# A change to a kernel

A Trainium2 kernel in Tile for eight cores. Each change is traced through the code before it is run; then its result is given, and at the end why.

## The inputs

From the reference program:

~~~python
D_MODEL = 2048
BATCH = 1
SEQ = 512
DEPTH = 1
CHUNK = 64
D_MIX = D_MODEL
SB_HEADS = 8
SB_HEAD_DIM = 128
SB_WIDTH = SB_HEADS * SB_HEAD_DIM
SB_BLOCK = 128
SG_GROUPS = 8
SG_WIDTH = D_MIX - SB_WIDTH
SG_GROUP_DIM = SG_WIDTH // SG_GROUPS
SG_BLOCK = 128
IN_WIDTH = 3 * SB_WIDTH + 2 * SG_WIDTH
PEER_HEADS = 8
PEER_N_KEYS = 128
PEER_N_EXPERTS = PEER_N_KEYS * PEER_N_KEYS
PEER_KEY_DIM = 128
PEER_TOPK = 16
PEER_TOKEN_BLOCK = 128
RMS_EPS = 1e-6
kernel_name = 'hybrid_stickbreak_gmlp_peer'
_drawn_inputs = setup_float32
def setup_float32(seed: int = 0) -> dict:
    key = jax.random.key(0)
    ks = jax.random.split(key, 16)
    f32 = jnp.float32
    nrm = lambda k, shape, scale: jax.random.normal(k, shape, f32) * scale
    gain = lambda k, shape: 1.0 + 0.02 * jax.random.normal(k, shape, f32)
    return {
        'x': jax.random.normal(ks[0], (BATCH, SEQ, D_MODEL), f32),
        'norm_mix': gain(ks[1], (DEPTH, D_MODEL)),
        'w_in': nrm(ks[2], (DEPTH, D_MODEL, IN_WIDTH), D_MODEL ** -0.5),
        'q_norm': gain(ks[3], (DEPTH, SB_HEAD_DIM)),
        'k_norm': gain(ks[4], (DEPTH, SB_HEAD_DIM)),
        'sg_norm': gain(ks[5], (DEPTH, SG_GROUPS, SG_GROUP_DIM)),
        'sg_w': nrm(ks[6], (DEPTH, SG_GROUPS, SG_BLOCK, SG_BLOCK), SG_BLOCK ** -0.5),
        'sg_b': 1.0 + 0.1 * jax.random.normal(ks[7], (DEPTH, SG_GROUPS, SG_BLOCK), f32),
        'out_norm_sb': gain(ks[8], (DEPTH, SB_WIDTH)),
        'out_norm_sg': gain(ks[9], (DEPTH, SG_WIDTH)),
        'w_out': nrm(ks[10], (DEPTH, D_MIX, D_MODEL), D_MIX ** -0.5),
        'norm_ffn': gain(ks[11], (DEPTH, D_MODEL)),
        'peer_w_query': nrm(ks[12], (DEPTH, D_MODEL, PEER_HEADS * 2 * PEER_KEY_DIM), D_MODEL ** -0.5),
        'peer_sub_keys': nrm(ks[13], (DEPTH, 2, PEER_N_KEYS, PEER_KEY_DIM), PEER_KEY_DIM ** -0.5),
        'peer_u': nrm(ks[14], (DEPTH, PEER_N_EXPERTS, D_MODEL), D_MODEL ** -0.5),
        'peer_v': nrm(ks[15], (DEPTH, PEER_N_EXPERTS, D_MODEL), PEER_HEADS ** -0.5),
    }
def setup_float32(seed=0):
    import zlib
    import numpy as np
    out = dict(_drawn_inputs(seed))
    spreads = {}
    factors = {'q_norm': 5.451,
     'k_norm': 5.368,
     'sg_norm': 4.2,
     'out_norm_sb': 3.449,
     'out_norm_sg': 3.451,
     'norm_ffn': 3.034}
    for name, (base, spread) in spreads.items():
        noise = np.random.default_rng([zlib.crc32(name.encode()), seed]).standard_normal(out[name].shape)
        drawn = base * np.exp(spread * noise) if base else spread * noise
        out[name] = __import__('jax').numpy.asarray(drawn.astype(out[name].dtype))
    for name, factor in factors.items():
        out[name] = (out[name] * factor).astype(out[name].dtype)
    return out
def setup_inputs():
    return {k: jnp.asarray(v).astype(jnp.bfloat16) for k, v in setup_float32(0).items()}
~~~

## The kernel

This version passes the check below. Parts that the changes do not touch are left out, as marked.

~~~python
from contextlib import ExitStack
import concourse.bass as bass
from concourse import mybir
from concourse.masks import make_identity
BF = mybir.dt.bfloat16
F32 = mybir.dt.float32
U32 = mybir.dt.uint32
AF = mybir.ActivationFunctionType
ALU = mybir.AluOpType
AX = mybir.AxisListType
GROUPS = [list(range(8))]
EPS = 1e-6
NEG = -3.0e38
KB = 1024
# ... lines 15 to 29 left out
def kernel(tc, ins, outs):
    nc = tc.nc
    out = outs[0]
    with ExitStack() as es:
        const = es.enter_context(tc.sbuf_pool(name="const", bufs=1))
        uvp = es.enter_context(tc.sbuf_pool(name="uvp", bufs=20))
        ph = es.enter_context(tc.sbuf_pool(name="ph", bufs=1))
# ... lines 37 to 45 left out
        def tpf(name):
            return pst.tile([128, 512], F32, name=name, tag="tp")
        def utp(name):
            return psu.tile([128, 1024], BF, name=name, tag="utp")
        def sm(shape, name, dt=F32):
            return small.tile(shape, dt, name=name, tag=name)
# ... lines 52 to 59 left out
        for c in range(4):
            w_c = ph.tile([128, 4, 640], BF, name=f"win{c}", offset=40 * KB + c * 5 * KB)
            win.append(w_c)
# ... lines 63 to 71 left out
        for s_ in (4, 3, 2):
            for c in range(4):
                load_w(c, s_)
# ... lines 75 to 87 left out
        def load_u(g, eng=None):
            us = uvp.tile([128, 2048], BF, name="us", tag="uv")
            (eng or nc.sync).dma_start(out=us[:], in_=ins["peer_u"][0, g * 128:(g + 1) * 128, :])
            return us
# ... lines 92 to 100 left out
        identf = const.tile([128, 128], F32, name="identf")
        make_identity(nc, identf[:])
        ones = const.tile([128, 128], BF, name="ones")
        nc.gpsimd.memset(ones[:], 1.0)
        onesf = const.tile([128, 128], F32, name="onesf")
        nc.gpsimd.memset(onesf[:], 1.0)
        negones = const.tile([128, 128], BF, name="negones")
        nc.gpsimd.memset(negones[:], -1.0)
        negtri = const.tile([128, 128], BF, name="negtri")
        nc.gpsimd.affine_select(out=negtri[:], in_=negones[:], pattern=[[-1, 128]], compare_op=ALU.is_ge,
                                fill=0.0, base=0, channel_multiplier=1)
# ... lines 112 to 114 left out
        nc.gpsimd.affine_select(out=maskneg[:], in_=zeros[:], pattern=[[1, 128]], compare_op=ALU.is_gt,
                                fill=-30000.0, base=0, channel_multiplier=-1)
# ... lines 117 to 119 left out
        nc.gpsimd.iota(iota[:], pattern=[[1, 128], [0, 16]], base=0, channel_multiplier=0,
                       allow_small_or_imprecise_dtypes=True)
        iota16 = const.tile([128, 16, 64], BF, name="iota16")
        nc.gpsimd.iota(iota16[:], pattern=[[1, 16], [0, 64]], base=0, channel_multiplier=0,
                       allow_small_or_imprecise_dtypes=True)
        nc.scalar.preload_act_table_set("natural_log_exp_and_others")
        def rstd_act(dst, src, scale):
            nc.scalar.activation(dst, src, AF.Ln, scale=scale, bias=eps[:, 0:1])
            nc.scalar.activation(dst, dst, AF.Exp, scale=-0.5)
# ... lines 129 to 131 left out
        def sumhilo(dst, allv, o=512, n=4):
            v = allv[:, :, o:o + 2 * n].rearrange("p r (h t) -> p t h r", h=2)
            nc.vector.tensor_reduce(out=dst, in_=v, axis=AX.XY, op=ALU.add)
        wP = tpf("wP")
        for _ in range(7):
# ... lines 137 to 141 left out
        ssx = sm([128, 16], "ssx")
        rsx = sm([128, 4], "rsx")
        junk = ph.tile([128, 512], BF, name="junk", offset=20 * KB)
        junk2 = ph.tile([128, 512], BF, name="junk2", offset=22 * KB)
        hT = ph.tile([128, 16, 512], BF, name="hT", offset=24 * KB)
        qP = big("qP")
        kP = big("kP")
        def xtr(c):
            for t in range(4):
                acc = ssx[:, c * 4 + t:c * 4 + t + 1]
                if t % 2 == 0:
                    nc.vector.scalar_tensor_tensor(out=junk2[:], in0=xt[c][:, t, :], scalar=1.0, in1=xt[c][:, t, :],
                                                   op0=ALU.mult, op1=ALU.mult, accum_out=acc)
                else:
                    nc.scalar.activation(junk[:], xt[c][:, t, :], AF.Square, accum_out=acc)
            for e in range(2):
# ... lines 158 to 162 left out
                for k in range(2):
                    kt = c * 4 + e * 2 + k
                    if e == 0:
                        nc.vector.tensor_scalar(out=hT[:, kt, :], in0=tp[:, k * 512:(k + 1) * 512],
                                                scalar1=gmix[:, kt:kt + 1], scalar2=None, op0=ALU.mult)
                    else:
                        nc.scalar.activation(hT[:, kt, :], tp[:, k * 512:(k + 1) * 512], AF.Copy,
                                             scale=gmix[:, kt:kt + 1])
        def xmm(c, s_, p):
            for k in range(4):
                kt = c * 4 + k
                nc.tensor.matmul(p[:], win[c][:, k, s_ * 128:(s_ + 1) * 128], hT[:, kt, :], start=kt == 0, stop=kt == 15)
# ... lines 175 to 180 left out
        nc.vector.tensor_reduce(out=rsx[:], in_=ssx[:].rearrange("p (c t) -> p t c", c=4), axis=AX.X, op=ALU.add)
        rstd_act(rsx[:], rsx[:], 1.0 / 2048)
        def bcast_rows(dst, col, n, pool, name):
            p = tpf(name + "P")
            for t in range(n):
                dg = pool(f"{name}dg{t}")
                nc.vector.tensor_scalar(out=dg[:], in0=identf[:], scalar1=col[:, t:t + 1], scalar2=None, op0=ALU.mult)
                nc.tensor.matmul(p[:, t * 128:(t + 1) * 128], onesf[:], dg[:], start=True, stop=True)
            nc.vector.tensor_copy(dst, p[:, 0:n * 128])
# ... lines 190 to 192 left out
        ust = [load_u(0), load_u(1)]
        for h in (1, 0):
            w = uvp.tile([128, 8, 256], BF, name="wo", tag="uv")
            nc.sync.dma_start(out=w[:], in_=ins["w_out"][0, h * 1024:(h + 1) * 1024, :].rearrange("(k p) c -> p k c", p=128))
            wo.insert(0, w)
        for h in range(2):
# ... lines 199 to 205 stand in the diff
            for _ in range(n):
                i = fills[0]
                if i >= 32:
                    break
                fills[0] += 1
                g, hf = i // 2, i % 2
                if hf == 0:
                    ut.append(uvp.tile([128, 16, 128], BF, name="ut", tag="uv"))
                if extra and i % 3 == 2:
                    tp = psb.tile([128, 1024], BF, name=f"ut{g}{hf}", tag="big")
                else:
                    tp = utp(f"ut{g}{hf}")
                for k in range(8):
                    kt = hf * 8 + k
                    nc.tensor.transpose(tp[:, k * 128:(k + 1) * 128], ust[g][:, kt * 128:(kt + 1) * 128], ident[:])
                got.append((tp, ut[g][:, hf * 8:(hf + 1) * 8, :].rearrange("p k e -> p (k e)"), hf))
            return got
        def fill_cp(got, engs):
            for (tp, dst, hf), e in zip(got, engs):
                if e == "A":
                    nc.scalar.copy(dst, tp[:])
                else:
                    nc.vector.tensor_copy(dst, tp[:])
        def fill(engs, extra=False):
            for e in engs:
                fill_cp(fill_mm(1, extra), e)
        def wcol(kt, s, n=1):
            return win[kt // 4][:, kt % 4, s * 128:(s + n) * 128]
        with tc.sbuf_pool(name="att", bufs=1) as att:
            def projT(s_, name):
                p = big(name)
                for kt in range(16):
                    nc.tensor.matmul(p[:], wcol(kt, s_), hT[:, kt, :], start=kt == 0, stop=kt == 15)
                return p
            def projt(s_, name, ts=(0, 1, 2, 3), p=None):
                p = p or big(name)
                for t in ts:
                    for kt in range(16):
                        nc.tensor.matmul(p[:, t * 128:(t + 1) * 128], hT[:, kt, t * 128:(t + 1) * 128], wcol(kt, s_),
                                         start=kt == 0, stop=kt == 15)
                return p
            rbx = ph.tile([128, 512], F32, name="rbx", offset=17 * KB)
            bcast_rows(rbx[:], rsx, 4, lambda nm: att.tile([128, 128], F32, name=nm, tag="dgx", bufs=4), "rbx")
            gpq = utp("gpq")
            nc.tensor.transpose(gpq[:, 0:2], prowq[0:2, :], ident[0:2, 0:2])
            gP = projt(4, "gP", (0, 1))
            qx = ph.tile([128, 512], F32, name="qx", offset=12 * KB)
            kx = ph.tile([128, 512], F32, name="kx", offset=14 * KB)
            qsq = att.tile([128, 512], BF, name="qsq")
            ksq = att.tile([128, 512], BF, name="ksq")
            nc.vector.tensor_tensor(out=qx[:], in0=qP[:], in1=rbx[:], op=ALU.mult)
            nc.scalar.activation(qsq[:], qx[:], AF.Square)
            nc.vector.tensor_tensor(out=kx[:], in0=kP[:], in1=rbx[:], op=ALU.mult)
# ... lines 259 to 261 left out
            nc.vector.tensor_scalar(out=gqk[:, 0:1], in0=gqk[:, 0:1], scalar1=128.0 ** -0.5, scalar2=None, op0=ALU.mult)
            qms = tpf("qms")
            nc.tensor.matmul(qms[:], ones[:], qsq[:], start=True, stop=True)
            projt(4, "gP", (2,), gP)
            kms = psu.tile([128, 512], F32, name="kms", tag="utp")
            nc.tensor.matmul(kms[:], ones[:], ksq[:], start=True, stop=True)
            projt(4, "gP", (3,), gP)
            def qk2(qx_, ms, gain, name):
                rs = att.tile([128, 512], F32, name="qkrs", bufs=2)
                rstd_act(rs[:], ms[:], 1.0 / 128)
                dst = att.tile([128, 512], F32, name=name + "n")
                nc.vector.scalar_tensor_tensor(out=dst[:], in0=qx_[:], scalar=gain, in1=rs[:],
                                               op0=ALU.mult, op1=ALU.mult)
# ... lines 275 to 281 stand in the diff
            zv = [z0[:, 0:512], z13[:, 0:384], z2[:, 0:256], z13[:, 384:512]]
            grp = [(z13, 512), (z0, 512), (z2, 256)]
            for j in (3, 1, 0, 2):
# ... lines 285 to 291 stand in the diff
            nc.tensor.transpose(gp2[:, 128:256], sgw[:], ident[:])
            nc.tensor.transpose(gp2[:, 256:384], skey[:, 0, :], ident[:])
            nc.tensor.transpose(gp2[:, 384:512], skey[:, 1, :], ident[:])
# ... lines 295 to 301 stand in the diff
            def nabs(i):
                z_, n = grp[i]
                ab[i] = ph.tile([128, n], F32, name=f"ab{i}", offset=i * 2 * KB)
                nc.scalar.activation(ab[i][:], z_[:, 0:n], AF.Abs)
                nc.scalar.activation(ab[i][:], ab[i][:], AF.Exp, scale=-1.0)
                nc.scalar.activation(ab[i][:], ab[i][:], AF.Ln, bias=1.0)
            def softp(i):
                z_, n = grp[i]
                f = ph.tile([128, n], F32, name=f"sp{i}", offset=6 * KB + i * 2 * KB)
                nc.vector.scalar_tensor_tensor(out=f[:], in0=z_[:, 0:n], scalar=0.0, in1=ab[i][:],
                                               op0=ALU.max, op1=ALU.add)
                sph[i] = att.tile([128, n], BF, name=f"sph{i}")
                spl[i] = att.tile([128, n], BF, name=f"spl{i}")
                nc.vector.tensor_copy(sph[i][:], f[:])
# ... lines 316 to 375 stand in the diff
                                           in1=bB[:, 0:128].unsqueeze(1).to_broadcast([128, 4, 128]),
                                           op0=ALU.mult, op1=ALU.add)
            nc.vector.tensor_tensor(out=ysg[:], in0=ysg[:], in1=uT[:], op=ALU.mult)
            def pay_y(src, gain, name):
                pay = att.tile([128, 520], BF, name=name + "pay")
                sq = att.tile([128, 512], BF, name=name + "ysq")
                if name == "sg":
                    nc.gpsimd.tensor_tensor(out=sq[:], in0=src, in1=src, op=ALU.mult)
                else:
                    nc.scalar.activation(sq[:], src, AF.Square)
                nc.vector.tensor_scalar(out=pay[:, 0:512], in0=src, scalar1=gain, scalar2=None, op0=ALU.mult)
                return pay, sq
            def pay_ss(pay, sq, name):
                sp = tpf(name + "ss")
                for t in range(4):
# ... lines 391 to 401 stand in the diff
            ysg_all = ph.tile([128, 8, 520], BF, name="sgall", offset=60 * KB)
# ... lines 403 to 413 stand in the diff
                rstd_act(rs[:], rs[:], 1.0 / 1024)
                return rs
            rs_sg = ystat(ysg_all, "rssg")
            xP = []
            x1t = ph.tile([128, 4, 256], F32, name="x1t", offset=24 * KB)
            for t in range(4):
                p = big(f"xP{t}")
                xP.append(p)
                for r in range(8):
                    nc.tensor.matmul(p[:, 0:256], ysg_all[:, r, t * 128:(t + 1) * 128], wo[1][:, r, :],
# ... lines 424 to 429 stand in the diff
            xgs = [None] * 4
            def x1_mm(t):
                p = xP[t]
                for r in range(8):
                    nc.tensor.matmul(p[:, 256:512], ysb_all[:, r, t * 128:(t + 1) * 128], wo[0][:, r, :],
                                     start=r == 0, stop=r == 7)
            def x1_el(t):
                x1f = ph.tile([128, 256], F32, name=f"x1f{t}", offset=28 * KB + t * KB)
                nc.vector.scalar_tensor_tensor(out=x1f[:], in0=xP[t][:, 256:512], scalar=rs_sb[:, t:t + 1],
                                               in1=x1t[:, t, :], op0=ALU.mult, op1=ALU.add)
                xg = ph.tile([128, 256], BF, name=f"xg{t}", offset=32 * KB + t * 512)
                nc.vector.tensor_tensor(out=xg[:], in0=x1f[:], in1=bB[:, 128:384], op=ALU.mult)
                xgs[t] = xg
                jk = ph.tile([128, 256], BF, name=f"jk{t}", offset=34 * KB + t * 512)
                nc.scalar.activation(jk[:], x1f[:], AF.Square, accum_out=ss2[:, t:t + 1])
                nc.scalar.copy(x1[:, t, :], x1f[:])
            h2p = [tpb("h2p0"), utp("h2p1")]
            h2pay = []
            def x1_tr(t):
                hf, i = t // 2, t % 2
                for j in range(2):
                    nc.tensor.transpose(h2p[hf][:, j * 256 + i * 128:j * 256 + (i + 1) * 128],
                                        xgs[t][:, j * 128:(j + 1) * 128], ident[:])
            def x1_pay(hf):
                pay = ph.tile([128, 516], BF, name=f"h2pay{hf}", offset=36 * KB + hf * 2 * KB)
                hilo(pay, ss2[:, 2 * hf:2 * hf + 2], 512, 2)
                nc.vector.tensor_copy(pay[:, 0:512], h2p[hf][:, 0:512])
                h2pay.append(pay)
# ... lines 458 to 471 left out
            h2 = [ph.tile([128, 8, 516], BF, name=f"h2{hf}", offset=hf * 8256) for hf in range(2)]
            with tc.collective(replica_groups=GROUPS, shared_outs=[h[:] for h in h2], sems=2) as cc:
                inc = [cc.remote_dma_broadcast_einops(h2[hf][:], h2pay[hf][:], remote_sem=cc.sems[hf],
                                                      repeat="R p f -> S p R f") for hf in range(2)]
                for hf in range(2):
                    cc.wait_inc(cc.sems[hf], inc[hf], acquire=[h2[hf][:]])
            fill("VAVAV", True)
        kts = [(r, j) for r in range(8) for j in range(2)]
        h2s = ph.tile([128, 16, 512], BF, name="h2s", offset=60 * KB)
        with tc.sbuf_pool(name="gb", bufs=1) as gb:
            qa = [big("qa0"), big("qa1")]
            rs2 = sm([128, 4], "rs2")
            def h2stat(hf):
                hs = slice(2 * hf, 2 * hf + 2)
                sumhilo(rs2[:, hs], h2[hf], 512, 2)
                rstd_act(rs2[:, hs], rs2[:, hs], 1.0 / 2048)
                rb = gb.tile([128, 256], BF, name=f"rb{hf}")
                return hs, rb
            def qmm(hf, m):
                for i, (r, j) in enumerate(kts):
                    nc.tensor.matmul(qa[m][:, hf * 256:(hf + 1) * 256], wq[(2 * r + j) // 8][:, (2 * r + j) % 8, m * 128:(m + 1) * 128],
# ... lines 493 to 499 stand in the diff
            qlo = [ph.tile([128, 512], BF, name=f"qlo{m}", offset=58 * KB + m * KB) for m in range(2)]
            qsq = [ph.tile([128, 512], BF, name=f"qsq{m}", offset=21 * KB + m * KB) for m in range(2)]
# ... lines 502 to 535 stand in the diff
            sP = [big("s1P"), big("s2P")]
            def score(m):
                for t in range(4):
# ... lines 539 to 560 stand in the diff
                for t in range(4):
                    s_in = sP[m][:, t * 128:(t + 1) * 128]
                    wk = gb.tile([128, 128], F32, name="wk", bufs=2)
                    nc.vector.max(out=tv[:, m, t, 0:8], in_=s_in)
                    nc.vector.match_replace(out=wk[:], in_to_replace=tv[:, m, t, 0:8], in_values=s_in, imm_value=NEG)
# ... lines 566 to 568 left out
            tib = gb.tile([128, 2, 64], BF, name="tib")
            nc.vector.tensor_copy(tib[:], ti[:].rearrange("p m t k -> p m (t k)"))
            cand = ph.tile([128, 4, 16, 16], F32, name="cand", offset=16896)
            nc.vector.tensor_tensor(out=cand[:], in0=tv[:, 0, :, :].unsqueeze(3).to_broadcast([128, 4, 16, 16]),
                                    in1=tv[:, 1, :, :].unsqueeze(2).to_broadcast([128, 4, 16, 16]), op=ALU.add)
            cv = gb.tile([128, 4, 16], F32, name="cv")
            ci = gb.tile([128, 4, 16], U32, name="ci")
            for t in range(4):
                c_in = cand[:, t, :, :].rearrange("p a b -> p (a b)")
                wk2 = gb.tile([128, 256], F32, name="wk2", bufs=2)
# ... lines 579 to 582 left out
                nc.vector.max_index(out=ci[:, t, 8:16], in_max=cv[:, t, 8:16], in_values=wk2[:])
            trip = gb.tile([128, 3, 64], BF, name="trip")
            gd = gb.tile([128, 4, 16], F32, name="gd")
            nc.vector.tensor_tensor(out=sc[:], in0=sc[:], in1=rs2[:], op=ALU.mult)
            nc.vector.tensor_tensor(out=gd[:], in0=cv[:], in1=cv[:, :, 0:1].to_broadcast([128, 4, 16]), op=ALU.subtract)
# ... lines 588 to 594 stand in the diff
            nc.vector.tensor_tensor(out=trip[:, 2, :].rearrange("p (t k) -> p t k", t=4), in0=gd[:],
                                    in1=gz[:].unsqueeze(2).to_broadcast([128, 4, 16]), op=ALU.mult)
            ab2 = gb.tile([128, 2, 64], U32, name="ab2")
            civ = ci[:].rearrange("p t k -> p (t k)")
            nc.vector.tensor_scalar(out=ab2[:, 0, :], in0=civ, scalar1=4, scalar2=None, op0=ALU.logical_shift_right)
            nc.vector.tensor_scalar(out=ab2[:, 1, :], in0=civ, scalar1=15, scalar2=None, op0=ALU.bitwise_and)
            abb = gb.tile([128, 2, 64], BF, name="abb")
            nc.vector.tensor_copy(abb[:], ab2[:])
            for m in range(2):
                eq = gb.tile([128, 16, 64], BF, name="eq")
                nc.vector.tensor_tensor(out=eq[:], in0=iota16[:],
                                        in1=abb[:, m, :].unsqueeze(1).to_broadcast([128, 16, 64]), op=ALU.is_equal)
                eqv = eq[:].rearrange("p a (t k) -> p t k a", t=4)
                pr_ = ph.tile([128, 4, 16, 16], BF, name=f"pr{m}", offset=56 * KB + m * 2 * KB)
                nc.vector.tensor_tensor(out=pr_[:], in0=eqv,
                                        in1=tib[:, m, :].rearrange("p (t a) -> p t a", t=4).unsqueeze(2).to_broadcast([128, 4, 16, 16]),
                                        op=ALU.mult)
                with nc.allow_low_precision("integers below 128 are exact in bf16"):
                    nc.vector.tensor_reduce(out=trip[:, m, :].rearrange("p (t k) -> p t k", t=4), in_=pr_[:],
                                            axis=AX.X, op=ALU.add)
            src = gb.tile([16, 8, 3, 64], BF, name="src")
            for q0, qn_ in ((0, 2), (2, 1)):
                tr = tpb(f"tr{q0}")
                for q in range(q0, q0 + qn_):
                    for t in range(4):
                        o = (q - q0) * 512 + t * 128
                        nc.tensor.transpose(tr[0:16, o:o + 128], trip[:, q, t * 16:(t + 1) * 16], ident[:])
# ... lines 622 to 628 stand in the diff
                                                     src[:].rearrange("p s q t -> p s (q t)"),
                                                     remote_sem=cc.sems[0], rearrange="R k S t -> S (R k) t")
                cc.wait_inc(cc.sems[0], inc, acquire=[rec[:]])
            gs = ph.tile([128, 128, 64], BF, name="gs", offset=40 * KB)
            for c in range(4):
                oh2 = gb.tile([128, 128, 16], BF, name="oh2", bufs=2)
                oh1 = gb.tile([128, 128, 16], BF, name="oh1", bufs=2)
                tsl = slice(c * 16, (c + 1) * 16)
                nc.vector.tensor_tensor(out=oh2[:], in0=iota[:],
                                        in1=rec[:, 1, tsl].unsqueeze(1).to_broadcast([128, 128, 16]), op=ALU.is_equal)
                nc.vector.tensor_tensor(out=oh1[:], in0=iota[:],
                                        in1=rec[:, 0, tsl].unsqueeze(1).to_broadcast([128, 128, 16]), op=ALU.is_equal)
                nc.vector.tensor_tensor(out=oh1[:], in0=oh1[:],
                                        in1=rec[:, 2, tsl].unsqueeze(1).to_broadcast([128, 128, 16]), op=ALU.mult)
                def gchunk(b, c=c, oh1=oh1, oh2=oh2):
# ... lines 644 to 650 left out
                    nc.scalar.copy(dst, srcv)
                ustage(6 + c, [(4 * b, lambda b=b: gchunk(b)) for b in range(4)])
            grec = ph.tile([128, 8, 16, 64], BF, name="grec", offset=0)
            with tc.collective(replica_groups=GROUPS, shared_outs=[grec[:]], sems=1) as cc:
                inc = cc.remote_dma_broadcast_einops(
                    grec[:].rearrange("p r g t -> p r (g t)"),
                    gs[:].rearrange("p (s g) t -> p s (g t)", s=8),
                    remote_sem=cc.sems[0], rearrange="R p S f -> S p R f")
                cc.wait_inc(cc.sems[0], inc, acquire=[grec[:]])
            for g in range(10, 16):
                ustage(g)
            vt = []
            for g in range(16):
                v_g = uvp.tile([128, 2048], BF, name="vt", tag="uv")
                nc.sync.dma_start(out=v_g[:], in_=ins["peer_v"][0, g * 128:(g + 1) * 128, :])
                vt.append(v_g)
            for g in range(16):
# ... lines 668 to 700 stand in the diff
                subs = []
                a = c0
                while a < c1:
                    n = min(512, c1 - a)
                    o = (a - c0) // 8
                    subs.append((a, n, o))
                    op = big(f"o{t}{a}")
                    for g in range(16):
                        nc.tensor.matmul(op[:, 0:n], act[:, g, t * 128:(t + 1) * 128], vt[g][:, a:a + n],
                                         start=g == 0, stop=g == 15)
                    f = n // 8
                    for i in range(n // 256):
                        b = a // 256 + i
                        ns = 256 // f
                        nc.vector.scalar_tensor_tensor(
                            out=part[:, ns * i:ns * (i + 1), o:o + f],
                            in0=x1[:, t, :].rearrange("p (s f) -> p s f", f=f),
# ... lines 718 to 731 stand in the diff
~~~

## The check

Each version is built for the chip and then run in the instruction-level simulator with its race detector on. The run must end, and the outputs must be finite and agree with the reference within bounds. A version can fail by a data race, a semaphore race, a deadlock, NaN or inf, wrong values, a read of memory that it has not written, or a refusal by the build. The simulator fills memory that was never written with NaN and refuses most reads of bytes that still belong to an earlier tile. Tile gives a tile its slot at its first write; tiles of one tag take their slots in the order in which the code first writes them, while other ready work may be reordered; a deadlock over slots is found when the kernel is built.

## Change 1, to the kernel above

~~~diff
--- before.py
+++ after.py
@@ -199,7 +199,7 @@
             w = uvp.tile([128, 8, 256], BF, name="wq", tag="uv")
             nc.sync.dma_start(out=w[:], in_=ins["peer_w_query"][0, h * 1024:(h + 1) * 1024, :].rearrange("(k p) c -> p k c", p=128))
             wq.append(w)
-        ust += [load_u(g) for g in range(2, 7)]
+        ust += [load_u(g) for g in range(2, 4)]
         fills = [0]
         def fill_mm(n, extra=False):
             got = []
@@ -275,7 +275,20 @@
                 return dst
             qn = qk2(qx, qms, gqk[:, 0:1], "q")
             kn = qk2(kx, kms, gqk[:, 1:2], "k")
-            fl = fill_mm(1)
+            vg = att.tile([128, 512], F32, name="vg")
+            for t in range(4):
+                nc.scalar.activation(vg[:, t * 128:(t + 1) * 128], gP[:, t * 128:(t + 1) * 128], AF.Gelu,
+                                     scale=rsx[:, t:t + 1])
+            nc.scalar.preload_act_table_set("natural_log_exp_and_others")
+            ssv = sm([128, 4], "ssv")
+            vsq = ph.tile([128, 512], F32, name="vsq", offset=22 * KB)
+            nc.vector.tensor_tensor(out=vsq[:], in0=vg[:], in1=vg[:], op=ALU.mult)
+            nc.vector.tensor_reduce(out=ssv[:], in_=vsq[:].rearrange("p (t c) -> p t c", t=4), axis=AX.X, op=ALU.add)
+            rsv = sm([128, 4], "rsv")
+            rstd_act(rsv[:], ssv[:], 1.0 / 128)
+            vb = att.tile([128, 4, 128], BF, name="vb")
+            nc.vector.tensor_tensor(out=vb[:], in0=vg[:].rearrange("p (t c) -> p t c", t=4),
+                                    in1=rsv[:].unsqueeze(2).to_broadcast([128, 4, 128]), op=ALU.mult)
             z0 = big("z0")
             z13 = big("z13")
             z2 = psu.tile([128, 512], F32, name="z2", tag="utp")
@@ -285,7 +298,6 @@
                 nc.tensor.matmul(zv[j], kn[:, j * 128:(j + 1) * 128], qn[:, j * 128:512], start=j != 1, stop=True,
                                  skip_group_check=j == 1)
                 nc.tensor.matmul(zv[j][:, 0:128], ident[:], maskneg[:], start=False, stop=True, skip_group_check=True)
-            fill_cp(fl, "V")
             uP = projT(3, "uP")
             gp2 = tpb("gp2")
             nc.tensor.transpose(gp2[:, 0:3], prows[0:3, :], ident[0:3, 0:3])
@@ -295,7 +307,7 @@
             bBp = psu.tile([128, 512], F32, name="bBp", tag="utp")
             nc.tensor.matmul(bBp[:, 0:128], ones[0:1, :], sgb[0:1, :], start=True, stop=True)
             nc.tensor.matmul(bBp[:, 128:384], ones[0:1, :], nfrow[0:1, :], start=True, stop=True)
-            vP = projt(2, "vP")
+            vP = projt(2, "vP", (0, 1))
             sph = [None] * 3
             spl = [None] * 3
             ab = [None] * 3
@@ -316,60 +328,25 @@
                 nc.vector.tensor_tensor(out=spl[i][:], in0=f[:], in1=sph[i][:], op=ALU.subtract)
             for i in range(3):
                 nabs(i)
-            vg = att.tile([128, 512], F32, name="vg")
-            for t in range(4):
-                nc.scalar.activation(vg[:, t * 128:(t + 1) * 128], gP[:, t * 128:(t + 1) * 128], AF.Gelu,
-                                     scale=rsx[:, t:t + 1])
             softp(0)
-            softp(1)
             us_ = ph.tile([128, 512], F32, name="us_", offset=20 * KB)
             nc.vector.tensor_tensor(out=us_[:], in0=uP[:], in1=rbx[:], op=ALU.mult)
             uT = att.tile([128, 512], BF, name="uT")
             nc.scalar.activation(uT[:], us_[:], AF.Gelu)
             nc.scalar.preload_act_table_set("natural_log_exp_and_others")
-            ssv = sm([128, 4], "ssv")
-            vsq = ph.tile([128, 512], F32, name="vsq", offset=22 * KB)
-            nc.vector.tensor_tensor(out=vsq[:], in0=vg[:], in1=vg[:], op=ALU.mult)
-            nc.vector.tensor_reduce(out=ssv[:], in_=vsq[:].rearrange("p (t c) -> p t c", t=4), axis=AX.X, op=ALU.add)
             gains = const.tile([128, 3], F32, name="gains")
             nc.vector.tensor_copy(gains[:], gp2[:, 0:3])
             sgwT = const.tile([128, 128], BF, name="sgwT")
             nc.vector.tensor_copy(sgwT[:], gp2[:, 128:256])
             nc.vector.memset(sgwT[64:128, 0:64], 0.0)
-            rsv = sm([128, 4], "rsv")
-            rstd_act(rsv[:], ssv[:], 1.0 / 128)
             skT = const.tile([128, 2, 128], BF, name="skT")
             nc.scalar.copy(skT[:].rearrange("p s n -> p (s n)"), gp2[:, 256:512])
             bB = const.tile([128, 384], F32, name="bB")
             nc.scalar.copy(bB[:], bBp[:, 0:384])
-            softp(2)
-            vb = att.tile([128, 4, 128], BF, name="vb")
-            nc.vector.tensor_tensor(out=vb[:], in0=vg[:].rearrange("p (t c) -> p t c", t=4),
-                                    in1=rsv[:].unsqueeze(2).to_broadcast([128, 4, 128]), op=ALU.mult)
-            hv = [[sph[1][:, 0:512], spl[1][:, 0:512]], [sph[0][:, 0:384], spl[0][:, 0:384]],
-                  [sph[2][:, 0:256], spl[2][:, 0:256]], [sph[0][:, 384:512], spl[0][:, 384:512]]]
-            wj = [None] * 4
-            def mass(j):
-                n = 512 - 128 * j
-                z_ = zv[j]
-                for jj in range(3, j, -1):
-                    for p in range(2):
-                        nc.tensor.matmul(z_[:, 128 * (jj - j):n], negones[:], hv[jj][p], start=False, stop=False,
-                                         skip_group_check=True)
-                for p in range(2):
-                    nc.tensor.matmul(z_[:, 0:n], negtri[:], hv[j][p], start=False, stop=p == 1, skip_group_check=True)
-                wj[j] = att.tile([128, n], BF, name=f"w{j}")
-                nc.scalar.activation(wj[j][:], z_[:, 0:n], AF.Exp)
-            vv = att.tile([128, 512], BF, name="vv")
-            for t in range(4):
-                nc.scalar.activation(vv[:, t * 128:(t + 1) * 128], vP[:, t * 128:(t + 1) * 128], AF.Copy,
-                                     scale=rsx[:, t:t + 1])
-            mass(3)
-            mass(2)
             mP = big("mP")
             for t in range(4):
                 nc.tensor.matmul(mP[:, t * 128:(t + 1) * 128], vb[:, t, :], sgwT[:], start=True, stop=True)
-            mass(1)
+            softp(1)
             ysg = att.tile([128, 512], F32, name="ysg")
             nc.vector.scalar_tensor_tensor(out=ysg[:].rearrange("p (t c) -> p t c", t=4),
                                            in0=mP[:].rearrange("p (t c) -> p t c", t=4), scalar=gains[:, 0:1],
@@ -391,11 +368,36 @@
                     nc.tensor.matmul(sp[:, t:t + 1], sq[:, t * 128:(t + 1) * 128], ones[:, 0:1], start=True, stop=True)
                 hilo(pay, sp[:, 0:4])
             pay_sg, sq_sg = pay_y(ysg[:], gains[:, 2:3], "sg")
+            projt(2, "vP", (2, 3), vP)
+            pay_ss(pay_sg, sq_sg, "sg")
+            softp(2)
+            hv = [[sph[1][:, 0:512], spl[1][:, 0:512]], [sph[0][:, 0:384], spl[0][:, 0:384]],
+                  [sph[2][:, 0:256], spl[2][:, 0:256]], [sph[0][:, 384:512], spl[0][:, 384:512]]]
+            wj = [None] * 4
+            def mass(j):
+                n = 512 - 128 * j
+                z_ = zv[j]
+                for jj in range(3, j, -1):
+                    for p in range(2):
+                        nc.tensor.matmul(z_[:, 128 * (jj - j):n], negones[:], hv[jj][p], start=False, stop=False,
+                                         skip_group_check=True)
+                for p in range(2):
+                    nc.tensor.matmul(z_[:, 0:n], negtri[:], hv[j][p], start=False, stop=p == 1, skip_group_check=True)
+                wj[j] = att.tile([128, n], BF, name=f"w{j}")
+                nc.scalar.activation(wj[j][:], z_[:, 0:n], AF.Exp)
+            mass(3)
+            mass(2)
+            vv = att.tile([128, 512], BF, name="vv")
+            for t in range(4):
+                nc.scalar.activation(vv[:, t * 128:(t + 1) * 128], vP[:, t * 128:(t + 1) * 128], AF.Copy,
+                                     scale=rsx[:, t:t + 1])
+            for g in range(4, 7):
+                ust.append(load_u(g, nc.scalar))
+            mass(1)
             mass(0)
             yP = big("yP")
             for j in range(4):
                 nc.tensor.matmul(yP[:, j * 128:512], vv[:, j * 128:(j + 1) * 128], wj[j][:], start=j == 0, stop=j == 3)
-            pay_ss(pay_sg, sq_sg, "sg")
             pay_sb, sq_sb = pay_y(yP[:], gains[:, 1:2], "sb")
             fl = fill_mm(2)
             pay_ss(pay_sb, sq_sb, "sb")
@@ -403,11 +405,9 @@
             ysb_all = ph.tile([128, 8, 520], BF, name="sball", offset=69 * KB)
             with tc.collective(replica_groups=GROUPS, shared_outs=[ysg_all[:], ysb_all[:]], sems=2) as cc:
                 i0 = cc.remote_dma_broadcast_einops(ysg_all[:], pay_sg[:], remote_sem=cc.sems[0], repeat="R p f -> S p R f")
+                cc.wait_inc(cc.sems[0], i0, acquire=[ysg_all[:]])
                 i1 = cc.remote_dma_broadcast_einops(ysb_all[:], pay_sb[:], remote_sem=cc.sems[1], repeat="R p f -> S p R f")
-                cc.wait_inc(cc.sems[0], i0, acquire=[ysg_all[:]])
                 cc.wait_inc(cc.sems[1], i1, acquire=[ysb_all[:]])
-            fill_cp(fl, "VA")
-            fill("VVAVA", True)
             def ystat(allv, name):
                 rs = sm([128, 4], name)
                 sumhilo(rs[:], allv)
@@ -424,6 +424,8 @@
                                      start=r == 0, stop=r == 7)
                 nc.vector.scalar_tensor_tensor(out=x1t[:, t, :], in0=p[:, 0:256], scalar=rs_sg[:, t:t + 1],
                                                in1=x_own[:, t, :], op0=ALU.mult, op1=ALU.add)
+            fill_cp(fl, "VA")
+            fill("VAV", True)
             rs_sb = ystat(ysb_all, "rssb")
             x1 = const.tile([128, 4, 256], BF, name="x1")
             ss2 = sm([128, 4], "ss2")
@@ -493,7 +495,8 @@
                                      h2[hf][:, r, j * 256:(j + 1) * 256], start=i == 0, stop=i == 15)
             def h2scale(hf, rb, r0, r1):
                 for r in range(r0, r1):
-                    nc.vector.tensor_tensor(out=h2s[:, 2 * r:2 * r + 2, hf * 256:(hf + 1) * 256],
+                    eng = nc.gpsimd if r >= 6 else nc.vector
+                    eng.tensor_tensor(out=h2s[:, 2 * r:2 * r + 2, hf * 256:(hf + 1) * 256],
                                             in0=h2[hf][:, r, 0:512].rearrange("p (j t) -> p j t", j=2),
                                             in1=rb[:].unsqueeze(1).to_broadcast([128, 2, 256]), op=ALU.mult)
             qhi = [ph.tile([128, 512], BF, name=f"qhi{m}", offset=56 * KB + m * KB) for m in range(2)]
@@ -502,34 +505,46 @@
             def qsplit(m):
                 nc.scalar.copy(qhi[m][:], qa[m][:])
                 nc.vector.tensor_tensor(out=qlo[m][:], in0=qa[m][:], in1=qhi[m][:], op=ALU.subtract)
-            def rbcast(hf, hs, rb):
-                return bcast_rows(rb[:], rs2[:, hs], 2,
-                                  lambda nm: gb.tile([128, 128], F32, name=nm, tag="dg2", bufs=4), f"rb{hf}")
+            def rb_mm(hf, hs):
+                p = tpf(f"rb{hf}P")
+                for t in range(2):
+                    dg = gb.tile([128, 128], F32, name=f"rb{hf}dg{t}", tag="dg2", bufs=4)
+                    nc.vector.tensor_scalar(out=dg[:], in0=identf[:], scalar1=rs2[:, 2 * hf + t:2 * hf + t + 1], scalar2=None,
+                                            op0=ALU.mult)
+                    nc.tensor.matmul(p[:, t * 128:(t + 1) * 128], onesf[:], dg[:], start=True, stop=True)
+                return p
             qmm(0, 0)
             hs0, rb0 = h2stat(0)
-            rbcast(0, hs0, rb0)
+            p0 = rb_mm(0, hs0)
+            nc.vector.tensor_copy(rb0[:], p0[:, 0:256])
             for g in range(7, 16):
                 ust.append(load_u(g, nc.scalar))
             qmm(0, 1)
-            h2scale(0, rb0, 0, 4)
+            h2scale(0, rb0, 6, 8)
+            h2scale(0, rb0, 0, 1)
             hs1, rb1 = h2stat(1)
-            rbcast(1, hs1, rb1)
-            h2scale(0, rb0, 4, 8)
+            h2scale(0, rb0, 1, 3)
+            p1 = rb_mm(1, hs1)
+            h2scale(0, rb0, 3, 6)
+            nc.vector.tensor_copy(rb1[:], p1[:, 0:256])
             qmm(1, 0)
-            h2scale(1, rb1, 0, 8)
+            h2scale(1, rb1, 6, 8)
+            h2scale(1, rb1, 0, 6)
             qsplit(0)
             qmm(1, 1)
             qsplit(1)
             for m in range(2):
                 nc.scalar.activation(qsq[m][:], qa[m][:], AF.Square)
             act = ph.tile([128, 16, 512], BF, name="act", offset=24 * KB)
-            def ustage(g, hooks=()):
+            def ustage(g, hooks=(), fin=True):
                 ap_ = big(f"a{g}")
                 for i in range(16):
                     for at, fn in hooks:
                         if at == i:
                             fn()
                     nc.tensor.matmul(ap_[:], ut[g][:, i, :], h2s[:, i, :], start=i == 0, stop=i == 15)
+                if not fin:
+                    return ap_
                 nc.scalar.activation(act[:, g, :], ap_[:], AF.Gelu)
             def fa():
                 fill("A")
@@ -539,22 +554,24 @@
                     for i, q_ in enumerate((qhi[m], qlo[m])):
                         nc.tensor.matmul(sP[m][:, t * 128:(t + 1) * 128], q_[:, t * 128:(t + 1) * 128], skT[:, m, :],
                                          start=i == 0, stop=i == 1)
-            score(0)
-            fill("A")
-            score(1)
             ssqP = tpf("ssqP")
-            for t in range(4):
-                for m in range(2):
-                    nc.tensor.matmul(ssqP[:, t:t + 1], qsq[m][:, t * 128:(t + 1) * 128], ones[:, 0:1],
-                                     start=m == 0, stop=m == 1)
             ssq = sm([128, 4], "ssq")
-            nc.scalar.copy(ssq[:], ssqP[:, 0:4])
+            def score1():
+                score(1)
+                for t in range(4):
+                    for m in range(2):
+                        nc.tensor.matmul(ssqP[:, t:t + 1], qsq[m][:, t * 128:(t + 1) * 128], ones[:, 0:1],
+                                         start=m == 0, stop=m == 1)
+                nc.scalar.copy(ssq[:], ssqP[:, 0:4])
+            fa()
+            a0 = ustage(0, ((3, lambda: score(0)), (8, score1), (13, fa)), False)
             sc = sm([128, 4], "sc")
             nc.vector.tensor_tensor(out=sc[:], in0=rs2[:], in1=rs2[:], op=ALU.mult)
             nc.vector.tensor_tensor(out=sc[:], in0=sc[:], in1=ssq[:, 0:4], op=ALU.mult)
             rstd_act(sc[:], sc[:], 1.0 / 256)
-            for g in range(3):
-                ustage(g, ((0, fa), (5, fa), (10, fa)))
+            nc.scalar.activation(act[:, 0, :], a0[:], AF.Gelu)
+            for g in range(1, 3):
+                ustage(g, ((0, fa), (4, fa), (8, fa), (12, fa)))
             tv = gb.tile([128, 2, 4, 16], F32, name="tv")
             ti = gb.tile([128, 2, 4, 16], U32, name="ti")
             for m in range(2):
@@ -588,7 +605,7 @@
             nc.vector.tensor_tensor(out=gd[:], in0=gd[:], in1=sc[:].unsqueeze(2).to_broadcast([128, 4, 16]), op=ALU.mult)
             nc.scalar.activation(gd[:], gd[:], AF.Exp)
             for g in range(3, 5):
-                ustage(g, ((0, fa), (5, fa), (10, fa)))
+                ustage(g, ((0, fa), (4, fa), (8, fa), (12, fa)))
             gz = sm([128, 4], "gz")
             nc.vector.tensor_reduce(out=gz[:], in_=gd[:], axis=AX.X, op=ALU.add)
             nc.vector.reciprocal(gz[:], gz[:])
@@ -622,7 +639,7 @@
                 for q in range(q0, q0 + qn_):
                     nc.vector.tensor_copy(src[:, :, q, :],
                                           tr[0:16, (q - q0) * 512:(q - q0 + 1) * 512].rearrange("p (s t) -> p s t", s=8))
-            ustage(5, ((0, fa), (5, fa), (10, fa)))
+            ustage(5, ((0, fa), (4, fa), (8, fa), (12, fa)))
             rec = gb.tile([128, 3, 64], BF, name="rec")
             with tc.collective(replica_groups=GROUPS, shared_outs=[rec[:]], sems=1) as cc:
                 inc = cc.remote_dma_broadcast_einops(rec[:].rearrange("p q t -> p (q t)"),
@@ -668,33 +685,26 @@
                 nc.vector.tensor_tensor(out=act[:, g, :].rearrange("p (r t) -> p r t", r=8),
                                         in0=act[:, g, :].rearrange("p (r t) -> p r t", r=8),
                                         in1=grec[:, :, g, :], op=ALU.mult)
-            pend = []
-            def finish_piece(n=1):
-                group = [pend.pop(0) for _ in range(n)]
-                rows = []
-                for t, c0, subs, w, base, rcv in group:
-                    oc = ph.tile([128, w], BF, name=f"oc{t}{c0}", offset=56 * KB + t * 512 + c0 // 4)
-                    with nc.allow_low_precision("summed in fp32, rounded once"):
-                        nc.vector.tensor_reduce(out=oc[:], in_=rcv[:].rearrange("p r f -> p f r"), axis=AX.X, op=ALU.add)
-                    rows.append((oc, ph.tile([128, 8, w], BF, name=f"orow{t}{c0}", offset=40 * KB + base)))
-                with tc.collective(replica_groups=GROUPS, shared_outs=[o[:] for _, o in rows], sems=n) as cc:
-                    inc = [cc.remote_dma_broadcast_einops(o[:], oc[:], remote_sem=sem, repeat="R p f -> S p R f")
-                           for (oc, o), sem in zip(rows, cc.sems)]
-                    for (oc, o), sem, i in zip(rows, cc.sems, inc):
-                        cc.wait_inc(sem, i, acquire=[o[:]])
-                for (t, c0, subs, w, base, rcv), (oc, orow) in zip(group, rows):
+            def comm(a2a=(), gather=()):
+                todo = [(rcv, part, dict(rearrange="R p S f -> S p R f")) for part, *_, rcv in a2a]
+                todo = [(o, oc, dict(repeat="R p f -> S p R f")) for _, oc, o in gather] + todo
+                with tc.collective(replica_groups=GROUPS, shared_outs=[d[:] for d, _, _ in todo], sems=len(todo)) as cc:
+                    inc = [cc.remote_dma_broadcast_einops(d[:], s_[:], remote_sem=sem, **kw)
+                           for (d, s_, kw), sem in zip(todo, cc.sems)]
+                    for (d, _, _), sem, i in zip(todo, cc.sems, inc):
+                        cc.wait_inc(sem, i, acquire=[d[:]])
+                for (part, t, c0, subs, w, base, rcv), oc, orow in gather:
                     for a, m, o in subs:
                         nc.sync.dma_start(
                             out=out[0, t * 128:(t + 1) * 128, a:a + m].rearrange("p (s f) -> p s f", s=8),
                             in_=orow[:, :, o:o + m // 8])
-            def send_pieces(ps_):
-                with tc.collective(replica_groups=GROUPS, shared_outs=[p[-1][:] for p in ps_], sems=len(ps_)) as cc:
-                    inc = [cc.remote_dma_broadcast_einops(p[-1][:], p[0][:], remote_sem=sem, rearrange="R p S f -> S p R f")
-                           for p, sem in zip(ps_, cc.sems)]
-                    for p, sem, i in zip(ps_, cc.sems, inc):
-                        cc.wait_inc(sem, i, acquire=[p[-1][:]])
-                pend.extend(p[1:] for p in ps_)
-            def piece(t, c0, c1, after=()):
+            def reduce(pc):
+                part, t, c0, subs, w, base, rcv = pc
+                oc = ph.tile([128, w], BF, name=f"oc{t}{c0}", offset=56 * KB + t * 512 + c0 // 4)
+                with nc.allow_low_precision("summed in fp32, rounded once"):
+                    nc.vector.tensor_reduce(out=oc[:], in_=rcv[:].rearrange("p r f -> p f r"), axis=AX.X, op=ALU.add)
+                return pc, oc, ph.tile([128, 8, w], BF, name=f"orow{t}{c0}", offset=40 * KB + base)
+            def piece(t, c0, c1, hook=None):
                 w = (c1 - c0) // 8
                 base = (t % 2) * 4 * KB + c0 * 2
                 part = ph.tile([128, 8, w], BF, name=f"part{t}{c0}", offset=base)
@@ -718,14 +728,21 @@
                             scalar=omask[:, 7 - b:8 - b],
                             in1=op[:, i * 256:(i + 1) * 256].rearrange("p (s f) -> p s f", f=f),
                             op0=ALU.mult, op1=ALU.add)
-                    if a in after:
-                        finish_piece()
+                    if hook and a == c0:
+                        hook()
                     a += n
                 rcv = ph.tile([128, 8, w], BF, name=f"rcv{t}{c0}", offset=8 * KB + base)
                 return (part, t, c0, subs, w, base, rcv)
-            send_pieces([piece(0, 0, 2048)])
-            send_pieces([piece(1, 0, 2048, (0,))])
-            send_pieces([piece(2, 0, 2048, (0,))])
-            send_pieces([piece(3, 0, 1024, (0,))])
-            send_pieces([piece(3, 1024, 1792, (1024,)), piece(3, 1792, 2048)])
-            finish_piece(2)
+            prev = piece(0, 0, 2048)
+            comm(a2a=[prev])
+            for t in (1, 2):
+                cur = piece(t, 0, 2048, lambda p=prev: comm(gather=[reduce(p)]))
+                comm(a2a=[cur])
+                prev = cur
+            cur = piece(3, 0, 1024, lambda: comm(gather=[reduce(prev)]))
+            comm(a2a=[cur])
+            red = []
+            p1 = piece(3, 1024, 1792, lambda: red.append(reduce(cur)))
+            p2 = piece(3, 1792, 2048)
+            comm(a2a=[p1, p2], gather=red)
+            comm(gather=[reduce(p1), reduce(p2)])
~~~

### Trace

1. Hunks in order.
 - `ust` preload shrinks from groups 2–6 to 2–3 (tag "uv", 20 slots).
 - `fill_mm(1)` before the z matmuls and its copy are dropped. The `vg`/`ssv`/`vsq`/`rsv`/`vb` chain moves ahead of `z0`.
 - `vP` is split into t = 0,1 and t = 2,3. `softp`, `mass`, `vv` and the sg payload are reordered. Groups 4–6 load from the scalar queue.
 - The first collective waits on sem 0 before the second send. The 2+5 fills become 2+3, after the xP loop.
 - `h2scale` uses GpSimd for r ≥ 6. `rbcast` becomes `rb_mm` plus a copy.
 - `score` and ssq move into the hooks of `ustage(0)`. Hooks elsewhere carry 4 fills.
 - The output tail is rewritten as `comm`, `reduce` and `piece(hook)`.

2. Do the fills still cover 32 halves?
 - `fill_mm(2)`: i = 0,1. "VAV": 2–4. "VAVAV": 5–9. Lone `fa()`: 10. `ustage(0)` at 13: 11.
 - `ustage(1)`: 12–15. `ustage(2)`: 16–19. Groups 3 and 4: 20–27. Group 5: 28–31.
 - That is exactly 32. `ustage(g)` for g ≤ 5 reads ut[g], complete by i = 2g+1: ut[0] by 1, ut[4] by 9, ut[5] by 11, all earlier in code. Groups 6–15 come after i = 31.

3. Are the `ust` indices right? The list is 0,1, then 2,3, then `ust.append(load_u(g, nc.scalar))` for 4–6, then 7–15. Transposes up to i = 9 need ust[4], appended before `mass(1)`. i = 10 needs ust[5], also present. No index precedes its append.

4. Can the 20 "uv" slots lock?
 - Write order: us0, us1, wo, wo, wq, wq, us2, us3, us4–6 (11 tiles), ut0–ut4 (16), us7–us15 (25), ut5 (26) onward.
 - us11–us15 need five returns: us0 after i = 1, us1 after 3, us2 after 5, and both wo tiles after x1. None depends on a later uv tile.
 - If slots rotate strictly, us15 takes a wq slot, freed after `qmm(1, 1)`. By data alone that reads h2 and wq only, which does not settle strict rotation.
 - ut8 is tile 29, needing nine returns: us0–us4, wo, wo, wq, wq. ut9 adds us5 (i = 11), ut10 adds us6 (i = 13).
 - ut15 is tile 36; strict rotation would want ut4, freed by `ustage(4)`, and ut15 is filled in `ustage(5)`. This closes if any free slot serves.

5. PSUM slots: the pool sizes are left out, so the dependencies are checked instead.
 - "big" order is qP, kP, gP, z0, z13, uP, vP, mP, yP, with gp2 among them if `tpb` uses that tag. gP is now emptied by `vg` before z0.
 - vP now spans mP. With z0, z13, vP and mP live, four slots are held; four xP tiles live together already demand that many. uP empties through `us_`, gp2 through `gains`, `sgwT` and `skT`, none waiting on vP or mP.
 - yP needs any one slot; `ysg` empties mP without yP.
 - Tag "utp": gpq, kms, z2, bBp, then the two fill tiles. bBp empties into `bB`, z2 after `mass(2)`, both before `fill_mm(2)` in code. No cycle.

6. Extra fill at i = 2: 2 % 3 == 2 with `extra` puts it on "big" while xP0–xP3 are live. Could it block them? If only four slots exist it waits for xP0. xP0 is released by `x1_el(0)`, which needs `rs_sb`, `ysb_all` and wo, none from that fill. h2p0, if behind it, waits too but nothing before it needs h2p0. By data alone this is a delay only.

7. Split `vP`: the second `projt(2, "vP", (2, 3), vP)` issues start=True in a bank holding finished columns 0–255. The Trainium skill's PSUM page says `first_mm` clears bits over the bank and not data. Groups 0,1 are closed with 16 matmuls each, so their sums stay. `vv` reads all four afterwards. win (40–60 KB) and hT (24–40 KB) must survive until then: ysg_all starts at 60 KB, and x1t at 24 KB is a later tile that waits for hT's release.

8. z banks: j = 3 starts z13, then j = 1 with start=False writes cleared columns. These lines are unchanged and no other group enters the bank before `mass`. `softp(0..2)` all precede `hv`, so sph/spl exist when `mass` names them, and z reads precede the accumulations in tracked order.

9. Moved chain names: `rsx` and gP (t = 0–3) are written before `vg`. `vsq` at 22–24 KB follows junk2 and stays below hT. `vb`, `sgwT`, `bB`, `uT` and `gains` are written before mP and ysg use them. A Gelu between Ln/Exp users costs table loads, which the skill's ScalarE page says the compiler back end places.

10. First collective: each core sends sg, waits for all sg, then sends sb and waits on sem 1. Does any core's sg send depend on another's sb? No: pay_sg needs only local data. The two semaphores stay distinct, so increments cannot satisfy the wrong wait. `fl` copies moved later do not feed it.

11. h2 stage: rows for hf 0 are 6–8, 0–1, 1–3, 3–6; for hf 1, 6–8, 0–6. All eight are covered. `rb0` is copied before its first use, and `rb1` after p1 and before `h2scale(1, ...)`. rs2 column 2·hf+t matches the old slice. The GpSimd operands h2s, h2 and rb are SBUF bf16; no PSUM, so the no-PSUM rule is kept, and both inputs come from other engines under Tile's dependencies.

12. `ustage(0)` hooks: a0 opens at i = 0, `score(0)` at 3, `score1` at 8. These write sP and ssqP, other tiles, hence other banks, so no start flag touches a0. ssqP groups run in turn per t. `ssq` is copied inside `score1`, which runs before the `sc` multiply. `act[:, 0, :]` is then written from a0, before act[0] is scaled by grec.

13. Tail, by hand.
 - p0 is sent. piece(1) at a = 0 calls reduce(p0) and gathers it; then p1 is sent. piece(2) gathers p1, and piece(3, 0, 1024) gathers p2. `lambda p=prev` binds early; the later lambdas run inside `piece`, before `prev` or `cur` rebinds.
 - piece(3, 1024, 1792) reduces `cur` at a = 1024 into `red`. The following `comm` carries three transfers on three semaphores. Then p1 and p2 are gathered. Seven pieces of work (0, 1, 2, 3a, 3b, 3c) cover all columns once: the count is six pieces, corrected.

14. Tail bytes: part at base, rcv at 8 KB + base, orow at 40 KB + base. For 3a base = 4096, size 2048; 3b 6144, size 1536; 3c 7680, size 512, ending at 8192. oc for t = 3 spans 1536–1792, 1792–1984 and 1984–2048 past 56 KB. All are disjoint within the mixed collective. rcv2 reuses rcv0 bytes only after reduce(p0), and orow2 reuses orow0 after its output DMA; both are tracked tile releases, with destinations declared in `shared_outs`. Tuple unpacking `part, *_, rcv` and the seven-field gather loop match `piece`'s return.

15. Weighing: no fault stands. The riskiest access is the "big" fill at i = 2 beside four live xP tiles; next is the three-transfer `comm`, closed by one semaphore per transfer and disjoint offsets. The unseen pool sizes and the collective's own handshake leave some doubt. A pass is forecast.

Verdict before the run: it passes the check (chance of passing: 82 in 100).

### Result

The version passed the check.

## Why change 1 passed

A near version read memory that it had not written, or went out of bounds:

~~~text
concourse.bass_interp.WorkerFailure: Worker process crashed during simulation: 1 (exit code 1), 2 (exit code 1), 3 (exit code 1), 4 (exit code 1), 5 (exit code 1), 6 (exit code 1), 7 (exit code 1), 8 (exit code 1)
Worker 1 raised RuntimeError: Attempt to read data for sbuf tensor ut_1590 (id: 192) accessed memory that's potentially conflicting with
- ut_822 (line 213, id: 106)
(The other workers' errors are in this exception's `raised`, and on stderr.)
~~~

From that version to this one:

~~~diff
--- before.py
+++ after.py
@@ -565,5 +565,5 @@
                 nc.scalar.copy(ssq[:], ssqP[:, 0:4])
             fa()
-            a0 = ustage(0, ((3, lambda: score(0)), (8, score1)), False)
+            a0 = ustage(0, ((3, lambda: score(0)), (8, score1), (13, fa)), False)
             sc = sm([128, 4], "sc")
             nc.vector.tensor_tensor(out=sc[:], in0=rs2[:], in1=rs2[:], op=ALU.mult)
~~~

It holds because every half of every `ut` tile is filled before `ustage` multiplies it. Sixteen groups need 32 halves. The printed calls give 2 from `fill_mm(2)`, 3 from "VAV", 5 from "VAVAV", 1 lone `fa()`, 1 from `(13, fa)`, then 4 each in `ustage(1)` to `ustage(5)`: 32. The passing kernel before the change also made 32: 1+2+5+5+1+9+6+3.

The near version lacks only `(13, fa)`, so it makes 31. Its last fill is i = 30, the first half of `ut[15]`; i = 31 never runs. No later line writes `ut[15][:, 8:16, :]`, yet `ustage(15)` multiplies `ut[g][:, i, :]` for all 16 i. Those bytes still belong to the earlier tile in that "uv" slot, which fits the message: `ut_1590` accessed memory "potentially conflicting with" `ut_822`. The message does not give the index, but by the count `ut[15]` is the only `ut` tile left with a half unwritten, so `ut_1590` is `ut[15]`; `ut_822` is an earlier `ut` (`ut[4]` if slots rotate strictly).

The deciding rule comes from the task's checker and the message: most reads of bytes that still belong to an earlier tile are refused. `if i >= 32: break` guards against too many fills but not too few.

The trace in hindsight. The forecast was right. Step 2 decided it: its count, 2+3+5+1+1+20 = 32, recounts correctly, though step 15 ranked other accesses as riskiest.

Steps 1 and 10 are each false on one point. Step 1 says the first collective "waits on sem 0 before the second send", and step 10 "waits for all sg, then sends sb". By default `cc.wait_inc` executes nothing and holds no engine; this core's later accesses to `ysg_all` wait, so the move does not hold the sb send. Step 13's "seven pieces" is six, as it corrected itself.

Steps 5 and 6 rest on left-out pool sizes; the pass settles these for the build and simulator. No chip run is shown.

To carry over. When a change redistributes calls that fill tiles through a shared counter, add up the calls over all sites and compare the total with what the consumers read; an upper-bound guard does not catch one too few.
